# A change to a kernel

A Trainium2 kernel in raw Bass. Each change is traced through the code before it is run; then its result is given, and at the end why.

## The inputs

From the reference program:

~~~python
D_MODEL = 1024
BATCH = 1
SEQ = 256
DEPTH = 1
GRID_W = 64
CTX_LEN = 256
N_HEADS = 8
N_KV_HEADS = 2
HEAD_DIM = 128
ROPE_THETA = 10000.0
Q_BLOCK = 128
CONV_DIM = 512
CONV_WIDTH = 31
FFN_DIM = 2816
FFN_CONV_WIDTH = 3
EPS = 1e-6
Q_DIM = N_HEADS * HEAD_DIM
KV_DIM = N_KV_HEADS * HEAD_DIM
IN_DIM = Q_DIM + 2 * KV_DIM + 2 * CONV_DIM + 2 * D_MODEL
SPLITS = (Q_DIM, Q_DIM + KV_DIM, Q_DIM + 2 * KV_DIM, Q_DIM + 2 * KV_DIM + 2 * CONV_DIM)
CHUNK = 64
HEAD_DIM_2 = 64
H_SB = 8
H_CH = 8
W_SB = H_SB * HEAD_DIM_2
W_CH = H_CH * HEAD_DIM_2
MIX_WIDTH = W_SB + W_CH
LOOKBACK = 8
BAND = (LOOKBACK + 1) * CHUNK
REL_CLIP = 128
D_FF = 2816
PLE_DIM = 256
NEG_INF = -1e30
_drawn_inputs = setup_inputs
def setup_inputs(seed=0):
    out = dict(first_inputs(seed))
    for name, value in second_inputs(seed + 1).items():
        if name != "x":
            out[name + "_2"] = value
    return out
def setup_inputs(seed=0):
    import zlib
    import numpy as np
    out = dict(_drawn_inputs(seed))
    spreads = {}
    factors = {'ctx': 3.254,
     'norm1_g': 8.0,
     'q_norm_g': 8.0,
     'k_norm_g': 8.0,
     'conv_dw_b': 6.132,
     'conv_ln_g': 23.648,
     'conv_ln_b': 23.872,
     'norm2_g': 6.739,
     'ffn_dw_b': 8.0,
     'rel_bias_2': 7.431,
     'g_ffn2_pre_2': 2.803,
     'g_ffn2_post_2': 4.09,
     'g_ple_post_2': 3.073}
    for name, (base, spread) in spreads.items():
        noise = np.random.default_rng([zlib.crc32(name.encode()), seed]).standard_normal(out[name].shape)
        drawn = base * np.exp(spread * noise) if base else spread * noise
        out[name] = __import__('jax').numpy.asarray(drawn.astype(out[name].dtype))
    for name, factor in factors.items():
        out[name] = (out[name] * factor).astype(out[name].dtype)
    return out
~~~

## The kernel

This version passes the check below. Parts that the changes do not touch are left out, as marked.

~~~python
from contextlib import ExitStack
import numpy as np
import concourse.bass as bass
from concourse import mybir
P = 128
D = 1024
KD = D // P
T = 256
TT = T // P
HD = 128
NH = 8
NKV = 2
# ... lines 13 to 17 left out
KF = F // P
NPAIR = KF // 2
# ... lines 20 to 23 left out
CH = 2048
NR = 4
# ... lines 26 to 36 left out
_n = 0
for _name, _rows in VROWS:
# ... lines 39 to 49 left out
for _h in range(NH):
# ... lines 51 to 55 left out
    for _ in range(MOD_PER_HEAD[_h]):
# ... lines 57 to 63 left out
    if _h == 6:
        STAGES.append(("ln_bc", 0, 1))
STAGES += [("pv7", 0, 1), ("convout1", 1, 2)]
ROTATE3 = {f"g{_h}" for _h in range(NH)} | {f"pv{_h}" for _h in range(NH)}
ROTATE3 |= {"ln_mean", "ln_var", "ln_bc", "convout0", "convout1"}
STAGES += [("attnout0", 1, 1), ("attnout1", 1, 1), ("g1b", 0, 2), ("attnout2", 1, 1), ("attnout3", 1, 1)]
# ... lines 70 to 76 stand in the diff
STREAM = [_c for _c in STREAM if _c[0] not in _ahead and not _c[0].startswith("mod")]
_heads = [(_name, 0) for _name in _ahead[:2]]
for _h in range(NH):
    _heads += [(f"{_block}.{_k}", 0) for _head, _block, _k in MOD_AT if _head == _h] + [(_ahead[2 + _h], 0)]
STREAM[_at:_at] = _heads
for _name, _chunks in (("scale2", (("attnout1", 0), ("wout", 0), ("wout", 3), ("up0", 0))),
                       ("gate2", tuple(("down0", _j) for _j in range(4, 8)))):
    for _j, _chunk in enumerate(_chunks):
        STREAM.insert(STREAM.index(_chunk), (_name, _j))
POS = {_chunk: _c for _c, _chunk in enumerate(STREAM)}
TP = 4
# ... lines 88 to 95 stand in the diff
_s = _free = 0
for _name, _nc, _na in STAGES:
    SPLIT[_name], ACC[_name] = _s, len(BANK)
    if _name.startswith("mod"):
        BANK += [MOD_BANK] * _na
        continue
    _s += _nc - WHOLE.get(_name, 0)
# ... lines 103 to 112 stand in the diff
        BANK += [TP + 3, 0, 1, 2]
        _free = 3
        continue
# ... lines 116 to 126 left out
    _banks = 3 if _name in ROTATE3 else NR
    for _ in range(_na):
        BANK.append(_free)
        _free = (_free + 1) % _banks
# ... lines 131 to 137 stand in the diff
def before_in_bank(i):
    last = [next((n for n in range(i - 1, -1, -1) if b in banks_of(n)), None) for b in banks_of(i)]
    return sorted({n for n in last if n is not None})
TOKEN_STAGES = ("kv", "wout", "down0", "down1", "va", "vb", "wout2", "down2", "gate")
USED = []
_u = 0
for _name, _nc, _na in STAGES:
    if _name.startswith("mod"):
        continue
    if _name == "q":
        USED += [("q_used", 2), ("q_used", 3), ("acc_ready", ACC["q"] + 4)]
        continue
# ... lines 150 to 159 stand in the diff
                _u += 1
                USED.append(("chunk_used", _u))
        else:
            USED.append(("acc_ready", ACC[_name] + _na // _nc * (_j + 1)))
FREED = {}
def _freed(stage, sem, first):
    n = {st[0]: st[2] for st in STAGES}[stage]
    for j in range(n):
        FREED[ACC[stage] + j] = (sem, first + j)
for _name in MOD_BLOCKS[1:]:
    FREED[MOD_ACC[_name]] = ("mod_out", MOD_N[_name])
_freed("q", "q_norm", 1)
_freed("kv", "q_norm", 5)
for _j in range(4):
# ... lines 174 to 182 left out
for _j in range(4):
    _freed(f"attnout{_j}", "at_sum", _j + 1)
_freed("g1b", "g1b_done", 1)
_freed("wout", "res_y", 1)
# ... lines 187 to 193 stand in the diff
    _freed(_name, "qk2", 2 * _n + 1)
_freed("kb1", "qk2", 8)
_freed("va", "v2", 1)
_freed("vb", "v2", 3)
for _n in range(2):
# ... lines 199 to 208 stand in the diff
    return (w, 0, 8, c0, 256)
def deep(w, r, c0):
    return (w, r, 4, c0, 512)
# ... lines 212 to 227 left out
for _j in range(2):
    SOURCE[f"convout{_j}"] = [deep("w_conv_out", 0, 512 * _j)]
for _j in range(NH):
    SOURCE[f"g{_j}"] = [square("w_in", G0 + 256 * _j)]
for _b, _name in enumerate(MOD_BLOCKS[1:]):
    for _k in range(KD):
        SOURCE[f"{_name}.{_k}"] = [("w_mod", _k, 1, (_b + 1) * MB * MW, MB * MW)]
for _b, _name in enumerate(DOTS):
    SOURCE[_name] = [("w_mod", 0, KD, (4 + _b) * D + 2 * P * _j, 2 * P) for _j in range(4)]
for _j in range(4):
    SOURCE[f"attnout{_j}"] = [square("w_attn_out", 256 * _j)]
for _n, (_gate, _up) in enumerate(((("w_up", 0), ("w_up", F)), (("w_ffn1_gate_2", 0), ("w_ffn1_up_2", 0)),
                                   (("w_ffn2_gate_2", 0), ("w_ffn2_up_2", 0)))):
    SOURCE[f"up{_n}"] = [square(w, c0 + 256 * _j) for _j in range(NPAIR) for w, c0 in (_gate, _up)]
for _n, _name in enumerate(("w_down", "w_ffn1_down_2", "w_ffn2_down_2")):
# ... lines 243 to 247 left out
glu_sig conv_in conv_dve ln_c ln_sq ln_ve ln_r ln_diag ln_n ln_y ln_hi ln_lo
sc_ready nm_ready p_exp p_rec p_scaled pt_ps pt_done a_hi a_lo g_raw g_sig at_hi at_sum yb_done ya_done mg_full mg_hi mg_lo
diag g1b_done gate_out gate_in res_y res_x ss_half fin_half2 cv_act cv_dve glu_act g_sum up_sum h_full h_hi h_lo
# ... lines 251 to 257 stand in the diff
        def sb(name, shape, dt=F32, where=ctx):
            return where.enter_context(nc.sbuf_tensor(name, shape, dt))
        raw = [sb(f"raw{i}", [P, CH]) for i in range(NR)]
        whi = [sb(f"whi{i}", [P, CH], F32R) for i in range(NR)]
        wlo = [sb(f"wlo{i}", [P, CH], F32R) for i in range(NR)]
        X = sb("X", [P, TT, D])
        phx = ExitStack()
        XN = sb("XN", [P, TT, D], F32, phx)
        FULL = sb("FULL", [P, KD, T], F32, phx)
# ... lines 267 to 274 left out
        xs = sb("x_parts", [P, KD, 2 * T], F32R)
        xhi, xlo = xs[:, :, 0:T], xs[:, :, T:2 * T]
# ... lines 277 to 310 left out
        bc = sb("bc", [P, 3, D])
# ... lines 312 to 314 left out
        phi = sb("p_hi", [P, 2, T], F32R, ph2)
        plo = sb("p_lo", [P, 2, T], F32R, ph2)
        ph2.close()
        ph3 = ExitStack()
        qk2t = [sb(f"qk2_{n}", [P, H2 // 2, T], F32, ph3) for n in ("qa", "ka", "qb", "kb")]
# ... lines 320 to 323 left out
        acc = ctx.enter_context(nc.psum_tensor("acc", [P, 2 * NR, 512], F32))
        tp = acc[:, TP:TP + 4, :]
# ... lines 326 to 335 left out
        def vec(name, n, off=0):
            at = VAT[name] + off
            return vt[:, 0, at:at + n]
        def accb(i):
            return acc[:, BANK[i], :]
        def half(buf, t):
            flat = buf[:, :, :].rearrange("p a b -> p (a b)")
            return flat[:, t * 512:(t + 1) * 512]
# ... lines 344 to 348 left out
        for name, j in STREAM:
            block, _, k = name.partition(".")
# ... lines 351 to 366 left out
        def _(sp):
            def slot_free(c):
                if c >= NR:
                    sem, value = kind[c - NR]
# ... lines 371 to 380 left out
            sp.dma_start(vt[:, :, :], a["vecs"]).then_inc(s["vec_in"], 16)
# ... lines 382 to 394 left out
            sp.dma_start(consts[:, C_FIRST:C_END], a["consts"][:, C_FIRST:C_END]).then_inc(s["rest_in"], 16)
            ring(POS["u", 1])
            sp.dma_start(CTX, a["ctx"].rearrange("(t p) d -> p t d", p=P)).then_inc(s["ctx_in"], 16)
            for name, j in STREAM[POS["u", 2]:]:
# ... lines 399 to 404 left out
                def chunk_load(m, q):
                    sp.dma_start(raw[(c0 + q) % NR][:, :].rearrange("p (a n) -> p a n", a=1),
                                 stream[bass.ds(c0 + 4 * m + q, 1), :, :].rearrange("a p n -> p a n"))\
                        .then_inc(landed[(c0 + q) % NR], 16)
                for q in range(6):
                    slot_free(c0 + q)
# ... lines 411 to 417 stand in the diff
                sp.wait_ge(s["out_x"], j + 1)
                sp.dma_start(a["out"][t * P:(t + 1) * P, b * 512:(b + 1) * 512], X[:, t, b * 512:(b + 1) * 512])\
                    .then_inc(s["out_done"], 16)
            sp.wait_ge(s["out_done"], 16 * 2 * TT)
        @block.gpsimd
        def _(pool):
            n_chain = [0]
            def chain(ins):
                n_chain[0] += 1
                ins.then_inc(s["pool_chain"], 1)
                pool.wait_ge(s["pool_chain"], n_chain[0])
# ... lines 429 to 433 left out
            def power(out, sem):
                pool.tensor_tensor(out, out, minus_half.broadcast_to([P, out.shape[1]]), ALU.pow).then_inc(sem, 1)
            def rsqrt(out, in_, width, sem):
                chain(pool.tensor_scalar(out, in_, 1.0 / width, EPS, ALU.mult, ALU.add))
                power(out, sem)
# ... lines 439 to 465 left out
            def norm(n, tiles=(0, 1)):
# ... lines 467 to 503 left out
            def post(m, n=None):
                for t in range(TT):
                    pool.wait_ge(s["f_ss"], 2 * TT * m + 2 * t + 2)
                    chain(pool.tensor_scalar(fri[:, t:t + 1], fss2[:, 2 * t:2 * t + 1], fss2[:, 2 * t + 1:2 * t + 2],
                                             EPS, ALU.add, ALU.add))
                    power(fri[:, t:t + 1], s["f_ri"])
                    if n is not None:
                        norm(n, (t,))
# ... lines 512 to 540 left out
        def _(pe):
            def chunk_ready(n):
                pe.wait_ge(s["lo_done"], n + 1)
            def bank_free(i):
                for was in before_in_bank(i):
                    sem, value = FREED[was]
                    pe.wait_ge(s[sem], value)
            def product(out, xh, xl, wh, wl, x_stationary, start, stop):
                if x_stationary:
                    pe.matmul(out, xh, wh, start=start, stop=False)
                    pe.matmul(out, xh, wl, start=False, stop=False)
                    return pe.matmul(out, xl, wh, start=False, stop=stop)
                pe.matmul(out, wh, xh, start=start, stop=False)
                pe.matmul(out, wh, xl, start=False, stop=False)
                return pe.matmul(out, wl, xh, start=False, stop=stop)
# ... lines 556 to 639 left out
            def transpose_tokens(n, source, ready="xn_ready", first=None, tiles=range(KD), banks=range(TP, TP + 4)):
# ... lines 641 to 647 left out
            def x_ready(n, b):
                if n in EDGES:
                    pe.wait_ge(s["bx_lo"], 4 * EDGES[n] + b + 1)
                else:
                    pe.wait_ge(s["xlo"], 4 * ((1, 5).index(n)) + b + 1)
            def edge_transposes(n, t):
                pe.wait_ge(s["xn_ready"], TT * n + t + 1)
                for k in EDGE_ORDER:
                    mm = pe.transpose(acc[:, X_BANKS[n] + k // 2, (k % 2) * T + t * P:(k % 2) * T + (t + 1) * P],
                                      XN[:, t, k * P:(k + 1) * P], ident)
                    if k % 2:
                        mm.then_inc(s["bt_act" if k < KD // 2 else "bt_dve"], 1)
# ... lines 660 to 674 left out
            def whole_pair(name, n):
                whole_products(name, n, 0, 0, 0)
                whole_products(name, n, 0, 0, 1)
                whole_products(name, n, 1, 0, 0)
                edge_transposes(n, 1)
                whole_products(name, n, 1, 0, 1)
                for j in range(2):
                    for o in range(2):
                        whole_products(name, n, j, 1, o)
# ... lines 684 to 867 left out
            for j in range(4):
                si, i = SPLIT[f"attnout{j}"], ACC[f"attnout{j}"]
# ... lines 870 to 879 left out
                mm.then_inc(s["acc_ready"], 1)
                if j == 1:
                    pe.wait_ge(s["diag"], 1)
                    for b in range(2):
                        bank_free(ACC["g1b"] + b)
                        pe.matmul(accb(ACC["g1b"] + b), negone, half(XN, 2 + b), start=True, stop=True)\
                            .then_inc(s["acc_ready"], 1)
            def first_tile_of_up():
                pe.wait_ge(s["g1b_done"], 2)
                edge_transposes(2, 0)
# ... lines 890 to 902 stand in the diff
                            x_ready(norm, k // 2)
# ... lines 904 to 925 stand in the diff
            def ffn_down(n):
                token_stage(SPLIT[f"down{n}"], ACC[f"down{n}"], 11, 2, 2, [(hhi, hlo, 0), (hhi, hlo, 1)], KF,
# ... lines 928 to 934 stand in the diff
                edge_transposes(3 + n, 0)
            def before_chunk(n, c):
                pe.wait_ge(s["h_lo"], NPAIR * n + c + 1)
# ... lines 938 to 1072 left out
            mixed(0, 1, [(0, 1), (1, 1)]).then_inc(s["chunk_used"], 1)
            pe.wait_ge(s["b_z"], 2 * H2)
            transpose_tokens(5, MX, tiles=range(KD // 2, KD), banks=MIX_BANKS)
            mixed(1, 1, [(0, 1), (1, 1)]).then_inc(s["chunk_used"], 1)
# ... lines 1077 to 1080 left out
                      [(k, b) for b in range(2) for k in range(2)])
            for b in range(2):
                for c in (2, 3):
# ... lines 1084 to 1102 stand in the diff
                if c == 0:
                    bank_free(i)
                w = [r[si % NR][:, :].rearrange("p (k n) -> p k n", k=2) for r in (whi, wlo)]
# ... lines 1106 to 1110 left out
                if c == 3:
                    mm.then_inc(s["acc_ready"], 1)
            for c in range(4):
# ... lines 1114 to 1116 left out
                pe.wait_ge(s["xlo"], 4 * 2 + c + 1)
                for b in range(2):
                    gate_products(0, b, c)
            for b in range(2):
                for c in range(4):
                    if b == 0:
                        pe.wait_ge(s["xlo"], 4 * 3 + c + 1)
                    gate_products(1, b, c)
        @block.scalar
        def _(act):
            n_split = [0]
            def split(si_slot, raw_slot, landed_at, used):
                act.wait_ge(landed[raw_slot], landed_at)
                if used is not None:
                    act.wait_ge(s[used[0]], used[1])
                act.copy(whi[si_slot][:, :], raw[raw_slot][:, :]).then_inc(s["hi_done"], 1)
            chunk_of = [c for c, (what, _) in enumerate(kind) if what == "lo_done"]
            def splits_to(n):
                while n_split[0] < min(n, N_SPLIT):
                    si = n_split[0]
                    c = chunk_of[si]
                    split(si % NR, c % NR, 16 * (c // NR + 1), USED[si - NR] if si >= NR else None)
                    n_split[0] += 1
            def bank_ready(i):
                act.wait_ge(s["acc_ready"], i + 1)
            def x_hi(n, gain, shift, dst, banks=range(4)):
                for b in banks:
# ... lines 1144 to 1147 left out
                    else:
                        for k in (2 * b, 2 * b + 1):
                            ins = act.activation(dst[:, k, :], ps[:, (k % 2) * T:(k % 2 + 1) * T], ACT.Identity,
                                                 scale=gain[:, k:k + 1], bias=0.0 if shift is None else shift(k))
                    ins.then_inc(s["xhi"], 1)
            def edge_x(n, t, gain, shift=None):
                for k in range(KD // 2):
                    if k % 2 == 0:
                        act.wait_ge(s["bt_act"], 4 * EDGES[n] + 2 * t + k // 2 + 1)
                    at = (k % 2) * T + t * P
                    act.activation(FULL[:, k, t * P:(t + 1) * P], acc[:, X_BANKS[n] + k // 2, at:at + P],
                                   ACT.Identity, scale=gain[:, k:k + 1],
                                   bias=0.0 if shift is None else shift(k)).then_inc(s["xf_act"], 1)
            def edge_hi(n):
                for b in range(4):
                    act.wait_ge(s["xf_act" if b < 2 else "xf_dve"], 8 * EDGES[n] + 4 + 2 * (b % 2) + 2)
                    act.copy(xhi[:, 2 * b:2 * b + 2, :], FULL[:, 2 * b:2 * b + 2, :]).then_inc(s["bx_hi"], 1)
# ... lines 1165 to 1174 left out
            def first_x(k):
                act.wait_ge(s["affine1"], k + 1)
                act.activation(FULL[:, k, :], FULL[:, k, :], ACT.Identity, scale=gainA[:, 0, k:k + 1],
                               bias=modv[:, k, 0:1]).then_inc(s["x0"], 1)
# ... lines 1179 to 1190 left out
            act.activation(FULL[:, 0, :], acc[:, 0, 0:T], ACT.Identity, scale=gainA[:, 0, 0:1],
                           bias=modv[:, 0, 0:1]).then_inc(s["x0"], 1)
# ... lines 1193 to 1280 left out
            for h in range(NH):
# ... lines 1282 to 1307 left out
                if h == 6:
                    act.wait_ge(s["ln_n"], 1)
                    for k in range(KC):
                        ins = act.activation(QT[:, k, :], conv[:, k, :], ACT.Silu, scale=vec("conv_ln_g", 1, k),
                                             bias=vec("conv_ln_b", 1, k))
                    ins.then_inc(s["ln_y"], 1)
                    act.wait_ge(s["ln_y"], 1)
                    act.copy(cvt_hi[:, :, :], QT[:, 0:4, :]).then_inc(s["ln_hi"], 1)
# ... lines 1316 to 1318 left out
            act.activation(XN[:, 0, :], bc[:, 1, :], ACT.Sigmoid).then_inc(s["c_sig"], 1)
# ... lines 1320 to 1323 left out
            for j in range(4):
                i = ACC[f"attnout{j}"]
                bank_ready(i)
                act.copy(FULL[:, 2 * j:2 * j + 2, :], acc[:, BANK[i]:BANK[i] + 2, 0:T]).then_inc(s["at_hi"], 1)
                splits_to(SPLIT["attnout0"] + 4 + j)
                act.wait_ge(s["mg_full"], j + 1)
                act.copy(xhi[:, 2 * j:2 * j + 2, :], FULL[:, 2 * j:2 * j + 2, :]).then_inc(s["mg_hi"], 1)
                if j == 1:
                    act.wait_ge(s["ln_lo"], 1)
                    for b in range(2):
                        bank_ready(ACC["g1b"] + b)
                        act.copy(bc[:, 0, b * 512:(b + 1) * 512], accb(ACC["g1b"] + b)).then_inc(s["g1b_done"], 1)
            splits_to(SPLIT["wout"] + 4)
            edge_x(2, 0, gainA[:, 2, :], lambda k: mod2[:, 8 + k:9 + k])
            splits_to(SPLIT["up0"] + 2)
            edge_x(2, 1, gainA[:, 2, :], lambda k: mod2[:, 8 + k:9 + k])
# ... lines 1340 to 1347 stand in the diff
                          ("acc_ready", i + 2 + o + 1 + 4 * m))
                def pair(j, q, first, gate):
                    if n == 0:
                        for o in range(2):
                            w = 2 * j + o
                            act.activation(half(XN, q)[:, o * T:(o + 1) * T], gate[:, o * T:(o + 1) * T],
                                           ACT.Identity, scale=vt[:, 2, bass.ds(KF + w, 1)],
                                           bias=vt[:, 2, bass.ds(3 * KF + w, 1)]).then_inc(s["cv_act"], 1)
# ... lines 1356 to 1358 left out
                        act.activation(half(XN, 2 + q), half(XN, q), ACT.Gelu_apprx_tanh).then_inc(s["glu_act"], 1)
                    else:
                        act.activation(half(XN, 2 + q), gate, ACT.Silu).then_inc(s["glu_act"], 1)
                        if not first:
                            yield
                    if not first:
                        yield
# ... lines 1366 to 1379 stand in the diff
                n_split[0] = si + 24
            ffn_up(0)
            splits_to(SPLIT["up1"])
            def final_square(t, b):
                act.wait_ge(s["res_x"], 4 + 2 * t + b + 1)
                act.activation(xs[:, 2 * t + b, :], X[:, t, b * 512:(b + 1) * 512], ACT.Square,
                               scale=float(D) ** -0.5, accum_out=fin4[:, 2 * t + b:2 * t + b + 1])\
# ... lines 1387 to 1399 left out
            def post(m, name, tiles=(0, 1), parts=None):
                for j in range(2 * tiles[0], 2 * tiles[-1] + 2) if parts is None else parts:
                    i = ACC[name] + j
                    bank_ready(i)
                    act.activation(half(XN, j), accb(i), ACT.Square, scale=float(D) ** -0.5,
                                   accum_out=fss2[:, j:j + 1]).then_inc(s["f_ss"], 1)
# ... lines 1406 to 1472 left out
            def band_exp(h):
# ... lines 1474 to 1476 left out
                for t, (lo, hi) in enumerate(((0, P), (P, SC))):
                    ins = act.activation(bpt[:, h % 2, lo:hi], bz[:, h % 2, lo:hi], ACT.Exp, scale=-1.0,
                                         bias=bmax[:, 2 * h + t:2 * h + t + 1],
# ... lines 1480 to 1485 left out
            for pair in range(H2 // 2):
                for h in (2 * pair, 2 * pair + 1):
                    act.wait_ge(s["b_tps"], h + 1)
                    if h >= 2:
                        act.wait_ge(s["acc_ready"], ACC[f"band{pair - 1}"] + 1)
                    act.copy(bt[:, h % 2, :], tp[:, 2 + h % 2, 0:SC]).then_inc(s["b_t"], 1)
                if pair + 1 < H2 // 2:
                    band_exp(2 * pair + 2)
# ... lines 1494 to 1514 stand in the diff
            splits_to(SPLIT["gate"] + 4)
            gate_hi(1)
            for t in range(TT):
                for j in (2 * t, 2 * t + 1):
                    i = ACC["gate"] + j
                    bank_ready(i)
                    act.activation(half(XN, j), accb(i), ACT.Sigmoid).then_inc(s["gate_s"], 1)
                    act.wait_ge(s["e_y"], j + 1)
                    act.activation(MX[:, t, (j % 2) * 512:(j % 2 + 1) * 512], half(XN, j), ACT.Square,
                                   scale=float(D) ** -0.5, accum_out=fss2[:, j:j + 1]).then_inc(s["f_ss"], 1)
        @block.vector
        def _(dve):
            n_split, n_chain, n_shift = [0], [0], [0]
            def chain(ins):
                n_chain[0] += 1
                ins.then_inc(s["dve_chain"], 1)
                dve.wait_ge(s["dve_chain"], n_chain[0])
            chunk_of = [c for c, (what, _) in enumerate(kind) if what == "lo_done"]
            def split(slot, raw_slot, n):
                dve.wait_ge(s["hi_done"], n)
                dve.tensor_tensor(wlo[slot][:, :], raw[raw_slot][:, :], whi[slot][:, :], ALU.subtract)\
                    .then_inc(s["lo_done"], 1)
            def splits_to(n):
                while n_split[0] < min(n, N_SPLIT):
                    si = n_split[0]
                    split(si % NR, chunk_of[si] % NR, si + 1)
                    n_split[0] += 1
            def split_half(h):
                si = n_split[0]
# ... lines 1544 to 1551 left out
            def bank_ready(i):
                dve.wait_ge(s["acc_ready"], i + 1)
# ... lines 1554 to 1583 left out
            def edge_x(n, t, gain, shift=None):
                for k in range(KD // 2, KD):
                    if k % 2 == 0:
                        dve.wait_ge(s["bt_dve"], 4 * EDGES[n] + 2 * t + k // 2 - 1)
                    at = (k % 2) * T + t * P
                    to, at = FULL[:, k, t * P:(t + 1) * P], acc[:, X_BANKS[n] + k // 2, at:at + P]
                    if shift is None:
                        ins = dve.tensor_scalar(to, at, gain[:, k:k + 1], None, ALU.mult)
                    else:
                        ins = dve.tensor_scalar(to, at, gain[:, k:k + 1], shift(k), ALU.mult, ALU.add)
                    ins.then_inc(s["xf_dve"], 1)
            def edge_lo(n):
                for b in range(4):
                    dve.wait_ge(s["bx_hi"], 4 * EDGES[n] + b + 1)
                    dve.tensor_tensor(xlo[:, 2 * b:2 * b + 2, :], FULL[:, 2 * b:2 * b + 2, :],
                                      xhi[:, 2 * b:2 * b + 2, :], ALU.subtract).then_inc(s["bx_lo"], 1)
# ... lines 1600 to 1603 left out
            def mod_out(block):
# ... lines 1605 to 1607 left out
                bias = vec("b_mod", 16, 16 * n)
# ... lines 1609 to 1624 left out
            def first_out(k):
                dve.wait_ge(s["mod_ps"], k + 1)
                by_part = modv[:, :, :].rearrange("p (q k) c -> p q k c", q=2)
                bias = vec("b_mod", 16).rearrange("p (q k c) -> p q k c", q=2, c=1)
# ... lines 1629 to 1842 left out
            def residual(name, t, b, gate, first):
# ... lines 1844 to 1846 left out
                dve.tensor_tensor(XN[:, t, at], accb(i), bc[:, gate, at], ALU.mult).then_inc(s["res_y"], 1)
                dve.wait_ge(s["res_y"], n)
                dve.tensor_tensor(X[:, t, at], X[:, t, at], XN[:, t, at], ALU.add).then_inc(s["res_x"], 1)
                dve.wait_ge(s["res_x"], n)
            def half_square(t, b, junk, v, eps, part, sem, out, done):
                if b:
                    dve.wait_ge(s[sem], t + 1)
                    dve.tensor_tensor_reduce(junk, v, v, 1.0 / D, part[:, t:t + 1], ALU.mult, ALU.add,
                                             out[:, t:t + 1]).then_inc(s[done], 1)
                else:
                    dve.tensor_tensor_reduce(junk, v, v, 1.0 / D, eps, ALU.mult, ALU.add,
                                             part[:, t:t + 1]).then_inc(s[sem], 1)
            dve.wait_ge(s["g1b_done"], 2)
            for t in range(TT):
# ... lines 1861 to 1864 left out
                if t == 0:
# ... lines 1866 to 1868 left out
                    chain(dve.scalar_tensor_tensor(gainA[:, 2, :], mod2[:, 16:24], 1.0, vec("norm2_g", 8), ALU.add,
                                                   ALU.mult))
                scale_tokens(2, t, X)
                edge_x(2, t, gainA[:, 2, :], lambda k: mod2[:, 8 + k:9 + k])
# ... lines 1873 to 1879 stand in the diff
                def taps(j, q, gate):
                    for tap, (dst, sr) in enumerate((((1, T), (0, T - 1)), ((0, T - 1), (1, T)))):
                        for o in range(2):
# ... lines 1883 to 1891 left out
                def low_part(j, q):
                    dve.wait_ge(s["h_hi"], pairs + j + 1)
                    dve.tensor_tensor(hlo[:, bass.ds(2 * j, 2), :], half(FULL, q).rearrange("p (o n) -> p o n", o=2),
                                      hhi[:, bass.ds(2 * j, 2), :], ALU.subtract).then_inc(s["h_lo"], 1)
                def add_halves(a, m, dst, sem):
                    dve.wait_ge(s["acc_ready"], a + 4 * m + 1)
                    parts = acc[:, BANK[a]:BANK[a] + 2, :].rearrange("p o (a n) -> p o n a", a=2)
                    dve.tensor_reduce(dst.rearrange("p (o n) -> p o n", o=2), parts, AX, ALU.add)\
# ... lines 1900 to 1911 stand in the diff
                        g, u = i + 2 + 2 * q, i + 3 + 2 * q
                        add_halves(g, m, half(FULL, 2 + q), "g_sum")
                        ahead(m, 2 * q)
                        if n == 0:
# ... lines 1916 to 1922 stand in the diff
                        low_part(j, q)
                n_split[0] = si + 24
            ffn_up(0)
            dve.wait_ge(s["h_full"], NPAIR)
# ... lines 1927 to 1933 left out
            def final_gain(t, b):
                at = slice(b * 512, (b + 1) * 512)
                dve.tensor_tensor(XN[:, t, at], X[:, t, at], bc[:, 2, at], ALU.mult).then_inc(s["fin_g"], 1)
# ... lines 1937 to 1963 left out
            def post(m, name, t, gain, factor, meanwhile=None):
                dve.wait_ge(s["fgain"], 16 * (m + 2))
                for b in range(2):
                    i = ACC[name] + 2 * t + b
                    dve.wait_ge(s["f_ss"], 2 * TT * m + 2 * t + b + 1)
                    dve.scalar_tensor_tensor(XN[:, t, b * 512:(b + 1) * 512], accb(i), factor,
                                             bc[:, gain, b * 512:(b + 1) * 512], ALU.mult, ALU.mult)\
                        .then_inc(s["f_y"], 1)
                if meanwhile is not None:
                    meanwhile()
                dve.wait_ge(s["f_ri"], TT * m + t + 1)
                dve.wait_ge(s["f_y"], 4 * m + 2 * t + 2)
                dve.scalar_tensor_tensor(X[:, t, :], XN[:, t, :], fri[:, t:t + 1], X[:, t, :], ALU.mult, ALU.add)\
                    .then_inc(s["f_x"], 1)
# ... lines 1978 to 2048 left out
            def group_scale(i, sem):
                dve.wait_ge(s["mx_ri"], i + 1)
                for t in range(TT):
                    at = MX[:, t, i * W2:(i + 1) * W2]
                    dve.tensor_scalar(at, at, mri[:, 2 * i + t:2 * i + t + 1], None, ALU.mult).then_inc(s[sem], 1)
# ... lines 2054 to 2076 left out
                dve.tensor_tensor_reduce(junk[:, 0:T], at, at, 1.0 / W2, mssh[:, t:t + 1], ALU.mult, ALU.add,
                                         mss[:, TT + t:TT + t + 1]).then_inc(s["mx_ss"], 1)
                dve.wait_ge(s["mx_ss"], TT + t + 1)
# ... lines 2080 to 2105 stand in the diff
            post(2, "down2", 1, 2, 0.5)
            splits_to(SPLIT["gate"] + 4)
            gate_lo(1)
            dve.wait_ge(s["f_x"], 6)
            dve.wait_ge(s["fgain"], 16 * 5)
# ... lines 2111 to 2117 stand in the diff
                    continue
                dve.wait_ge(s["f_ri"], TT * 3 + t + 1)
                for b in range(2):
                    at = slice(b * 512, (b + 1) * 512)
                    dve.wait_ge(s["out_y"], 2 * t + b + 1)
                    dve.scalar_tensor_tensor(X[:, t, at], half(FULL, 2 * t + b), fri[:, t:t + 1], X[:, t, at],
                                             ALU.mult, ALU.add).then_inc(s["out_x"], 1)
# ... lines 2125 to 2136 left out
        at = ang[t * P:(t + 1) * P]
# ... lines 2138 to 2196 left out
~~~

## The check

Each version is built for the chip and then run in the instruction-level simulator with its race detector on. The run must end, and the outputs must be finite and agree with the reference within bounds. A version can fail by a data race, a semaphore race, a deadlock, NaN or inf, wrong values, a read of memory that it has not written, or a refusal by the build. The simulator fills memory that was never written with NaN and refuses most reads of bytes that still belong to an earlier tile.

## Change 1, to the kernel above

~~~diff
--- before.py
+++ after.py
@@ -70,7 +70,7 @@
 STAGES += [("wout", 4, 4), ("up0", 22, 22), ("down0", 11, 4), ("up1", 22, 22), ("down1", 11, 4)]
 STAGES += [("qa", 2, 2), ("ka", 2, 2), ("va", 2, 2), ("vb", 2, 2), ("stick0", 0, 1), ("qb", 2, 2), ("kb0", 1, 1),
            ("stick1", 0, 1), ("kb1", 1, 1), ("band0", 0, 1), ("band1", 0, 1), ("band2", 0, 1), ("band3", 0, 1),
-           ("wout2", 4, 4), ("up2", 22, 22), ("proj", 1, 0), ("down2", 11, 4), ("gate", 4, 4)]
+           ("wout2", 4, 4), ("proj", 1, 4), ("up2", 22, 22), ("down2", 11, 4), ("gate", 4, 4)]
 STREAM = [(_name, _j) for _name, _nc, _ in STAGES for _j in range(_nc)]
 _ahead = ["g1", "g2"] + [f"g{_h}" for _h in range(3, NH)] + ["convout0", "convout1", "attnout0"]
 _at = STREAM.index(("g0", 0)) + 1
@@ -88,8 +88,9 @@
 UP_BANKS = {"up0": (0, TP), "up1": (TP, 0), "up2": (0, TP)}
 X_BANKS = {2: TP, 3: 0, 4: TP, 6: TP}
 MIX_BANKS = (2, 3, TP, TP + 1)
-WHOLE = {"q": 1, "up0": 2, "up1": 2, "up2": 2, "qa": 2}
-UP_FIRST = {"up0": 2, "up1": TP, "up2": 2}
+WHOLE = {"q": 1, "up0": 2, "up1": 2, "qa": 2}
+UP_FIRST = {"up0": (2, 3), "up1": (TP, TP + 1), "up2": (2, 0)}
+SUMS = {0: 0, 1: NPAIR - 1, 2: 2 * (NPAIR - 1) + 1}
 EDGES = {2: 0, 3: 1, 4: 2, 6: 3}
 EDGE_ORDER = (0, 1, 4, 5, 2, 3, 6, 7)
 SPLIT, ACC, BANK = {}, {}, []
@@ -103,10 +104,10 @@
     if _name == "g0" or _name == "attnout0" or _name.startswith("down"):
         _free = 0
     if _name in UP_BANKS:
-        BANK += [UP_FIRST[_name], UP_FIRST[_name] + 1]
+        BANK += UP_FIRST[_name]
         BANK += [UP_BANKS[_name][_j // 2 % 2] + 2 * (_j % 2) for _j in range(2, _na)]
         continue
-    if _name == "down0":
+    if _name in ("down0", "down2", "gate"):
         BANK += [TP + _j for _j in range(_na)]
         continue
     if _name == "u":
@@ -131,7 +132,7 @@
 N_SPLIT = _s
 MOD_N = {"modB": KD + 1}
 MOD_ACC = {"modB": ACC[f"modB.{KD - 1}"]}
-UP_ACC = {ACC[_name] + _j for _name in UP_BANKS for _j in range(2, 22)}
+UP_ACC = {ACC[_name] + _j for _name in UP_BANKS for _j in range(WHOLE.get(_name, 0), 22)}
 UP_ACC |= {ACC[f"attnout{_j}"] for _j in range(4)}
 def banks_of(i):
     return (BANK[i], BANK[i] + 1) if i in UP_ACC else (BANK[i],)
@@ -150,10 +151,7 @@
     _runs = 1
     for _j in range(WHOLE.get(_name, 0), _nc):
         _per = _nc // _runs
-        if _name == "proj":
-            _u += 1
-            USED.append(("chunk_used", _u))
-        elif _name in TOKEN_STAGES:
+        if _name in TOKEN_STAGES:
             if _j % _per == _per - 1:
                 USED.append(("acc_ready", ACC[_name] + _na // _runs * (_j // _per + 1)))
             else:
@@ -187,7 +185,8 @@
 _freed("down0", "res_y", 5)
 for _n in range(3):
     for _j in range(22):
-        FREED[ACC[f"up{_n}"] + _j] = ("up_sum", (NPAIR - 1) * _n + _j // 2) if _j > 1 else ("h_full", NPAIR * _n + 1)
+        FREED[ACC[f"up{_n}"] + _j] = ("h_full", NPAIR * _n + 1) if _j < WHOLE.get(f"up{_n}", 0) else \
+            ("up_sum", SUMS[_n] + _j // 2)
 for _n, _name in enumerate(("down1", "wout2", "down2")):
     _freed(_name, "f_y", 4 * _n + 1)
 for _n, _name in enumerate(("qa", "ka", "qb", "kb0")):
@@ -199,10 +198,11 @@
     _freed(f"stick{_n}", "stick_o", _n + 1)
 for _n in range(H2 // 2):
     _freed(f"band{_n}", "band_o", _n + 1)
+_freed("proj", "pw_done", 1)
 _freed("gate", "gate_s", 1)
 for _name in ("wout", "down0", "down1", "wout2", "down2", "gate"):
     assert BANK[ACC[_name]] % 2 == 0, _name
-for _first, _next in (("wout", "up0"), ("down0", "up1"), ("down1", "qa"), ("wout2", "up2")):
+for _first, _next in (("wout", "up0"), ("down0", "up1"), ("down1", "qa"), ("wout2", "proj")):
     assert BANK[ACC[_first]] == BANK[ACC[_next]], _next
 U0, G0 = NH * HD + 2 * NKV * HD, NH * HD + 2 * NKV * HD + 2 * CD
 def square(w, c0):
@@ -251,7 +251,7 @@
 fin_sq fin_ss fin_ss2 fin_ri fin_g fin_x f_ss f_ri f_y f_x fgain
 qk2 v2 z_ps z_abs z_exp z_ln sp_raw sp_ready sp_hi sp_lo tri_r arg_ready a_raw a_ready stick_o
 b_ps b_z b_exp b_tps b_t band_o mx_ss mx_half mx_ri mx_scaled
-p_ps pt_hi pt_lo pw_done gate_s e_y out_y out_x dve_chain pool_chain out_done""".split()
+p_ps pt_hi pt_lo pw_done pw_moved x6_act gate_s e_y out_y out_x dve_chain pool_chain out_done""".split()
 def build(nc, a):
     ctx = ExitStack()
     with ctx:
@@ -411,7 +411,7 @@
                     chunk_load(0, q)
                 with sp.Fori(0, 4) as m:
                     for q in range(4):
-                        sp.wait_ge(s["lo_done"], SPLIT[name] + 4 * m + q + 1)
+                        sp.wait_ge(s["lo_done"], SPLIT[name] + 2 - WHOLE.get(name, 0) + 4 * m + q + 1)
                         chunk_load(m, 6 + q)
             for j in range(2 * TT):
                 t, b = j // 2, j % 2
@@ -890,13 +890,31 @@
             token_stage(SPLIT["wout"], ACC["wout"], 4, 2, 2, x_tiles, KD,
                         lambda c: pe.wait_ge(s["mg_lo"], c + 1), tail=4, hook=first_tile_of_up)
             def ffn_up(n):
-                si, i = SPLIT[f"up{n}"], ACC[f"up{n}"] + 2
+                si, i = SPLIT[f"up{n}"] + 2 - WHOLE.get(f"up{n}", 0), ACC[f"up{n}"] + 2
+                def high_products(j, norm=None):
+                    pe.wait_ge(s["hi_done"], si - 2 + j + 1)
+                    bank_free(i - 2 + j)
+                    w = whi[(si - 2 + j) % NR][:, :].rearrange("p (k n) -> p k n", k=KD)
+                    for k in range(KD):
+                        if norm is not None and k % 2 == 0:
+                            x_ready(norm, k // 2)
+                        for o in range(2):
+                            pe.matmul(acc[:, BANK[i - 2 + j] + o, :], w[:, k, o * P:(o + 1) * P], xs[:, k, :],
+                                      start=(k == 0), stop=False)
+                def low_products(j):
+                    chunk_ready(si - 2 + j)
+                    w = wlo[(si - 2 + j) % NR][:, :].rearrange("p (k n) -> p k n", k=KD)
+                    for k in range(KD):
+                        for o in range(2):
+                            mm = pe.matmul(acc[:, BANK[i - 2 + j] + o, T:2 * T], w[:, k, o * P:(o + 1) * P],
+                                           xhi[:, k, :], start=False, stop=(k == KD - 1))
+                    mm.then_inc(s["acc_ready"], 1)
                 def chunk(m, q, norm=None):
-                    pe.wait_ge(s["hi_done"], si + 4 * m + q + 1)
+                    pe.wait_ge(s["lo_done"], si + 4 * m + q + 1)
                     if isinstance(m, int):
                         bank_free(i + q)
                     else:
-                        pe.wait_ge(s["up_sum"], (NPAIR - 1) * n + 2 * m + q // 2 - 1)
+                        pe.wait_ge(s["up_sum"], SUMS[n] + 2 * m + q // 2 - 1)
                     w = [r[(si + q) % NR][:, :].rearrange("p (k n) -> p k n", k=KD) for r in (whi, wlo)]
                     for k in range(KD):
                         if norm is not None and k % 2 == 0:
@@ -904,22 +922,26 @@
                         for o in range(2):
                             pe.matmul(acc[:, BANK[i + q] + o, :], w[0][:, k, o * P:(o + 1) * P], xs[:, k, :],
                                       start=(k == 0), stop=False)
-                    pe.wait_ge(s["lo_done"], si + 4 * m + q + 1)
-                    for k in range(KD):
                         for o in range(2):
                             mm = pe.matmul(acc[:, BANK[i + q] + o, T:2 * T], w[1][:, k, o * P:(o + 1) * P],
                                            xhi[:, k, :], start=False, stop=(k == KD - 1))
                     mm.then_inc(s["acc_ready"], 1)
-                whole_pair(f"up{n}", (2, 3, 6)[n])
+                if n < 2:
+                    whole_pair(f"up{n}", (2, 3)[n])
+                else:
+                    high_products(0, 6)
+                    high_products(1)
+                    low_products(0)
+                    low_products(1)
                 for q in range(4):
-                    chunk(0, q, (2, 3, 6)[n] if q == 0 else None)
+                    chunk(0, q, (2, 3)[n] if n < 2 and q == 0 else None)
                 with pe.Fori(1, 5) as m:
                     for q in range(4):
                         chunk(m, q)
             def gate_transposes(t):
                 pe.wait_ge(s["f_x"], 4 + t + 1)
                 for k in range(KD):
-                    mm = pe.transpose(tp[:, k // 2, (k % 2) * T + t * P:(k % 2) * T + (t + 1) * P],
+                    mm = pe.transpose(acc[:, k // 2, (k % 2) * T + t * P:(k % 2) * T + (t + 1) * P],
                                       X[:, t, k * P:(k + 1) * P], ident)
                     if k % 2:
                         mm.then_inc(s["xt_ps"], 1)
@@ -928,7 +950,7 @@
                             lambda c: before_chunk(n, c), tail=2 if n == 2 else 4, hook=lambda: after_down(n))
             def after_down(n):
                 if n == 2:
-                    pe.wait_ge(s["pw_done"], 4)
+                    pe.wait_ge(s["up_sum"], SUMS[2] + NPAIR - 1)
                     gate_transposes(0)
                     return
                 pe.wait_ge(s["up_sum"], (n + 1) * (NPAIR - 1))
@@ -1084,19 +1106,27 @@
                     mm = mixed(c, 1, [(0, b), (1, b)])
                     if b == 1 and c == 2:
                         mm.then_inc(s["chunk_used"], 1)
+            w_proj = [r[SPLIT["proj"] % NR][:, :].rearrange("p (k n) -> p k n", k=2) for r in (whi, wlo)]
+            def proj_products(t, b, k):
+                i = ACC["proj"] + 2 * t + b
+                if k == 0:
+                    bank_free(i)
+                mm = product(accb(i), phi[:, k, t * P:(t + 1) * P], plo[:, k, t * P:(t + 1) * P],
+                             w_proj[0][:, k, b * 512:(b + 1) * 512], w_proj[1][:, k, b * 512:(b + 1) * 512], True,
+                             k == 0, k == 1)
+                if k == 1:
+                    mm.then_inc(s["acc_ready"], 1)
+            chunk_ready(SPLIT["proj"])
+            for k in range(2):
+                proj_products(0, 0, k)
             edge_transposes(6, 0)
+            for t, b in ((0, 1), (1, 0)):
+                for k in range(2):
+                    proj_products(t, b, k)
+            proj_products(1, 1, 0)
+            edge_transposes(6, 1)
+            proj_products(1, 1, 1)
             ffn_up(2)
-            si = SPLIT["proj"]
-            chunk_ready(si)
-            pe.wait_ge(s["up_sum"], 3 * (NPAIR - 1) - 1)
-            w = [r[si % NR][:, :].rearrange("p (k n) -> p k n", k=2) for r in (whi, wlo)]
-            for k in range(2):
-                for t in range(TT):
-                    for b in range(2):
-                        mm = product(tp[:, 2 * t + b, :], phi[:, k, t * P:(t + 1) * P], plo[:, k, t * P:(t + 1) * P],
-                                     w[0][:, k, b * 512:(b + 1) * 512], w[1][:, k, b * 512:(b + 1) * 512], True,
-                                     k == 0, k == 1)
-            mm.then_inc(s["chunk_used"], 1)
             ffn_down(2)
             def gate_products(t, b, c):
                 i, si = ACC["gate"] + 2 * t + b, SPLIT["gate"] + c
@@ -1340,8 +1370,7 @@
             edge_hi(2)
             splits_to(SPLIT["up0"] + 4)
             def ffn_up(n):
-                si, i, c = SPLIT[f"up{n}"], ACC[f"up{n}"], POS[f"up{n}", 0]
-                assert n_split[0] == si + 4
+                si, i, c = SPLIT[f"up{n}"] + 2 - WHOLE.get(f"up{n}", 0), ACC[f"up{n}"], POS[f"up{n}", 0]
                 pairs = NPAIR * n
                 def ahead(m, o):
                     split((si + o) % NR, (c + 2 + o) % NR, 16 * ((c + 2 + o) // NR + 2 + m),
@@ -1366,14 +1395,20 @@
                     act.wait_ge(s["h_full"], pairs + j + 1)
                     act.copy(hhi[:, bass.ds(2 * j, 2), :],
                              half(FULL, q).rearrange("p (o n) -> p o n", o=2)).then_inc(s["h_hi"], 1)
-                act.wait_ge(s["acc_ready"], i + 1)
-                for _ in pair(0, 1, True, accb(i)):
-                    pass
+                if n < 2:
+                    act.wait_ge(s["acc_ready"], i + 1)
+                    for _ in pair(0, 1, True, accb(i)):
+                        pass
+                else:
+                    act.wait_ge(s["g_sum"], SUMS[n])
+                    for o, _ in enumerate(pair(0, 1, False, half(FULL, 3))):
+                        splits_to(si + 3 + o)
+                assert n_split[0] == si + 4
                 with act.Fori(0, 5) as m:
                     for q in range(2):
                         if n == 0:
                             ahead(m, 2 * q)
-                        act.wait_ge(s["g_sum"], (NPAIR - 1) * n + 2 * m + q + 1)
+                        act.wait_ge(s["g_sum"], SUMS[n] + 2 * m + q + 1)
                         for o, _ in enumerate(pair(2 * m + q + 1, q, False, half(FULL, 2 + q))):
                             if n or o:
                                 ahead(m, 2 * q + o)
@@ -1494,21 +1529,47 @@
                     band_exp(2 * pair + 3)
             splits_to(SPLIT["wout2"] + 4)
             x_hi(5, vec("g_out_sb_2", 8), None, xhi, range(2, 4))
+            splits_to(SPLIT["proj"] + 1)
             post(1, "wout2", (0,))
+            splits_to(SPLIT["up2"] + 1)
             post(1, "wout2", (1,))
-            edge_x(6, 0, vec("g_ffn2_pre_2", 8))
             splits_to(SPLIT["up2"] + 2)
-            edge_x(6, 1, vec("g_ffn2_pre_2", 8))
-            edge_hi(6)
+            def x6(k, t, sem):
+                act.activation(FULL[:, k, t * P:(t + 1) * P],
+                               acc[:, X_BANKS[6] + k // 2, (k % 2) * T + t * P:(k % 2) * T + (t + 1) * P],
+                               ACT.Identity, scale=vec("g_ffn2_pre_2", 1, k), bias=0.0).then_inc(s[sem], 1)
+            def x6_hi(b):
+                act.copy(xhi[:, 2 * b:2 * b + 2, :], FULL[:, 2 * b:2 * b + 2, :]).then_inc(s["bx_hi"], 1)
+            def proj_out(t):
+                for b in range(2):
+                    bank_ready(ACC["proj"] + 2 * t + b)
+                    act.copy(bc[:, 0, b * 512:(b + 1) * 512] if t == 0 else half(XN, b),
+                             accb(ACC["proj"] + 2 * t + b)).then_inc(s["pw_done"], 1)
+            for k in EDGE_ORDER:
+                if k % 2 == 0:
+                    act.wait_ge(s["bt_act" if k < KD // 2 else "bt_dve"], 4 * EDGES[6] + k // 2 % 2 + 1)
+                x6(k, 0, "x6_act")
+            proj_out(0)
+            for b in range(4):
+                if b < 2:
+                    act.wait_ge(s["bt_act"], 4 * EDGES[6] + 2 + b + 1)
+                    for k in (2 * b, 2 * b + 1):
+                        x6(k, 1, "x6_act")
+                    act.wait_ge(s["x6_act"], 8 + 2 * b + 2)
+                else:
+                    act.wait_ge(s["xf_dve"], 8 * EDGES[6] + 2 * (b - 2) + 2)
+                x6_hi(b)
+            proj_out(1)
             splits_to(SPLIT["up2"] + 4)
             ffn_up(2)
+            act.wait_ge(s["pw_moved"], 2)
             splits_to(SPLIT["gate"] + 2)
             post(2, "down2", parts=(0, 1, 2))
             def gate_hi(t):
                 for b in range(4):
                     act.wait_ge(s["xt_ps"], 4 * (3 + t) + b + 1)
                     act.copy(xhi[:, 2 * b:2 * b + 2, t * P:(t + 1) * P],
-                             tp[:, b, :].rearrange("p (k n) -> p k n", k=2)[:, :, t * P:(t + 1) * P])\
+                             acc[:, b, :].rearrange("p (k n) -> p k n", k=2)[:, :, t * P:(t + 1) * P])\
                         .then_inc(s["xhi"], 1)
             gate_hi(0)
             post(2, "down2", parts=(3,))
@@ -1873,7 +1934,7 @@
             edge_lo(2)
             splits_to(SPLIT["up0"] + 3)
             def ffn_up(n):
-                si, i, c = SPLIT[f"up{n}"], ACC[f"up{n}"], POS[f"up{n}", 0]
+                si, i, c = SPLIT[f"up{n}"] + 2 - WHOLE.get(f"up{n}", 0), ACC[f"up{n}"], POS[f"up{n}", 0]
                 pairs = NPAIR * n
                 def ahead(m, o):
                     split((si + o) % NR, (c + 2 + o) % NR, si + o + 5 + 4 * m)
@@ -1900,12 +1961,25 @@
                         .then_inc(s[sem], 1)
                 if n == 0:
                     taps(0, 1, accb(i))
-                splits_to(si + 4)
-                dve.wait_ge(s["glu_act"], pairs + 1)
-                dve.wait_ge(s["acc_ready"], i + 2)
-                dve.wait_ge(s["bx_lo"], 4 * EDGES[(2, 3, 6)[n]] + 4)
-                dve.tensor_tensor(half(FULL, 1), accb(i + 1), half(XN, 3), ALU.mult).then_inc(s["h_full"], 1)
-                low_part(0, 1)
+                if n < 2:
+                    splits_to(si + 4)
+                    dve.wait_ge(s["glu_act"], pairs + 1)
+                    dve.wait_ge(s["acc_ready"], i + 2)
+                    dve.wait_ge(s["bx_lo"], 4 * EDGES[(2, 3)[n]] + 4)
+                    dve.tensor_tensor(half(FULL, 1), accb(i + 1), half(XN, 3), ALU.mult).then_inc(s["h_full"], 1)
+                    low_part(0, 1)
+                else:
+                    dve.wait_ge(s["bx_lo"], 4 * EDGES[6] + 4)
+                    splits_to(si + 1)
+                    add_halves(i, 0, half(FULL, 3), "g_sum")
+                    splits_to(si + 2)
+                    add_halves(i + 1, 0, half(FULL, 1), "up_sum")
+                    dve.wait_ge(s["glu_act"], pairs + 1)
+                    dve.wait_ge(s["up_sum"], SUMS[n])
+                    dve.tensor_tensor(half(FULL, 1), half(FULL, 1), half(XN, 3), ALU.mult).then_inc(s["h_full"], 1)
+                    splits_to(si + 3)
+                    low_part(0, 1)
+                    splits_to(si + 4)
                 with dve.Fori(0, 5) as m:
                     for q in range(2):
                         j = 2 * m + q + 1
@@ -1916,7 +1990,7 @@
                             taps(j, q, half(FULL, 2 + q))
                         add_halves(u, m, half(FULL, q), "up_sum")
                         dve.wait_ge(s["glu_act"], pairs + j + 1)
-                        dve.wait_ge(s["up_sum"], (NPAIR - 1) * n + 2 * m + q + 1)
+                        dve.wait_ge(s["up_sum"], SUMS[n] + 2 * m + q + 1)
                         dve.tensor_tensor(half(FULL, q), half(FULL, q), half(XN, 2 + q), ALU.mult)\
                             .then_inc(s["h_full"], 1)
                         ahead(m, 2 * q + 1)
@@ -2080,26 +2154,39 @@
             group_scale(1, "xn_ready")
             splits_to(SPLIT["wout2"] + 4)
             x_lo(5, vec("g_out_sb_2", 8), None, xhi, xlo, range(2, 4))
+            splits_to(SPLIT["proj"] + 1)
             post(1, "wout2", 0, 1, 1.0)
             norm_tile(5, 0, "f_x", TT + 1)
-            post(1, "wout2", 1, 1, 1.0, lambda: edge_x(6, 0, vec("g_ffn2_pre_2", 8)))
+            post(1, "wout2", 1, 1, 1.0)
             norm_tile(5, 1, "f_x", TT + 2)
-            edge_x(6, 1, vec("g_ffn2_pre_2", 8))
-            edge_lo(6)
-            splits_to(SPLIT["up2"] + 3)
+            def x6(b):
+                dve.wait_ge(s["bt_dve"], 4 * EDGES[6] + 2 + b - 1)
+                for k in (2 * b, 2 * b + 1):
+                    dve.tensor_scalar(FULL[:, k, P:T], acc[:, X_BANKS[6] + k // 2, (k % 2) * T + P:(k % 2) * T + T],
+                                      vec("g_ffn2_pre_2", 1, k), None, ALU.mult).then_inc(s["xf_dve"], 1)
+            def x6_lo(b):
+                dve.wait_ge(s["bx_hi"], 4 * EDGES[6] + b + 1)
+                dve.tensor_tensor(xlo[:, 2 * b:2 * b + 2, :], FULL[:, 2 * b:2 * b + 2, :],
+                                  xhi[:, 2 * b:2 * b + 2, :], ALU.subtract).then_inc(s["bx_lo"], 1)
+            x6(2)
+            x6_lo(0)
+            x6(3)
+            for b in range(1, 4):
+                x6_lo(b)
+            splits_to(SPLIT["up2"] + 2)
             ffn_up(2)
             splits_to(SPLIT["down2"] + 4)
-            dve.wait_ge(s["chunk_used"], USED[SPLIT["proj"]][1])
+            dve.wait_ge(s["pw_done"], 4)
             dve.wait_ge(s["h_lo"], 3 * NPAIR)
-            for q in range(4):
-                dve.tensor_copy(half(FULL, q), tp[:, q, :]).then_inc(s["pw_done"], 1)
+            for b in range(2):
+                dve.tensor_copy(half(FULL, 2 + b), half(XN, b)).then_inc(s["pw_moved"], 1)
             splits_to(SPLIT["gate"] + 2)
             def gate_lo(t):
                 for b in range(4):
                     dve.wait_ge(s["xhi"], 4 * (2 + t) + b + 1)
                     at = slice(t * P, (t + 1) * P)
                     dve.tensor_tensor(xlo[:, 2 * b:2 * b + 2, at],
-                                      tp[:, b, :].rearrange("p (k n) -> p k n", k=2)[:, :, at],
+                                      acc[:, b, :].rearrange("p (k n) -> p k n", k=2)[:, :, at],
                                       xhi[:, 2 * b:2 * b + 2, at], ALU.subtract).then_inc(s["xlo"], 1)
             post(2, "down2", 0, 2, 0.5)
             gate_lo(0)
@@ -2111,7 +2198,8 @@
             for j in range(2 * TT):
                 t, at = j // 2, slice(j % 2 * 512, (j % 2 + 1) * 512)
                 dve.wait_ge(s["gate_s"], j + 1)
-                dve.tensor_tensor(half(XN, j), half(XN, j), half(FULL, j), ALU.mult).then_inc(s["e_y"], 1)
+                dve.tensor_tensor(half(XN, j), half(XN, j), bc[:, 0, at] if t == 0 else half(FULL, j), ALU.mult)\
+                    .then_inc(s["e_y"], 1)
                 dve.wait_ge(s["e_y"], j + 1)
                 dve.tensor_tensor(half(FULL, j), half(XN, j), bc[:, 1, at], ALU.mult).then_inc(s["out_y"], 1)
                 if j % 2 == 0:
~~~

### Trace

1. Hunks in order.
- STAGES: `proj` moves ahead of `up2` and gets 4 accumulators.
- `up2` leaves WHOLE; `UP_FIRST["up2"]=(2,0)`; SUMS = {0:0, 1:10, 2:21} (NPAIR=11).
- `down2` and `gate` take banks 4-7.
- UP_ACC covers all 22 `up2` accumulators (two banks each).
- USED for `proj` takes the generic branch; FREED gains `proj` on `pw_done`; bank assert `wout2`/`proj`; new semaphores `pw_moved`, `x6_act`.
- SP, ACT, DVE, PE offsets `+ 2 - WHOLE`.
- PE: `high_products`, `low_products`, `chunk` waits `lo_done` first; `gate_transposes` into banks 0-3; `after_down(2)` waits `up_sum`; `proj_products` between the edge transposes.
- ACT: `x6`, `x6_hi`, `proj_out` (writes `bc[:,0]`, XN halves 0,1), first pair through `g_sum`.
- DVE: `x6`, `x6_lo`, first pair by `add_halves`, copy XN 0,1 to FULL 2,3, final product reads `bc[:,0]`.

2. Banks. Old `gate_transposes` used banks 4-7 while `down2` took `_free=0`, banks 0-3. `wout2` took 4 banks in rotation; the assert `BANK[wout2]==BANK[next]` holds for any four-bank rotation, now with `proj` next. The old assert gave BANK[wout2]=UP_FIRST["up2"]=2, so `wout2` is 2,3,0,1 and `proj` is 2,3,0,1. The assert holds. X_BANKS[6]=4, so edge transposes stay in 4-7, clear of `proj`. `up2`: j0 banks 2,3; j1 banks 0,1; j2 4,5; j3 6,7; j4 0,1; j5 2,3; j20 0,1; j21 2,3.

3. Sum counts. n=0 gives 10, n=1 brings 20, the first pair of n=2 makes 21=SUMS[2], the loop ends at 31. FREED of `up2` j is `up_sum` 21+j//2: j0,j1 at 21, when both `add_halves` have run in DVE order. PE loop m=1, q=0 is j=6 (banks 4,5), last used by j2, pair 1, `up_sum` 22; wait 21+2+0-1=22. m=4, q=3 is j=21: 21+8+1-1=29, previous j17 needs 21+8=29. `after_down(2)` waits 31, the last sum, before banks 0-3 are overwritten. `down2` banks 4-7 follow j18, j19 through `bank_free`. The counts agree.

4. Splits. With S=SPLIT["up2"], si=S+2, proj is S-1. ACT `splits_to(S)` needs USED[S-5], a `wout2` chunk 0 `chunk_used`, issued early. S+1 and S+2 need chunks 1 and 2 of `wout2`. `splits_to(S+4)` splits S+2 (USED of wout2 chunk 3, acc+4) and S+3 (USED of proj, `acc_ready` ACC+4), both met after `proj_out(1)`. S+4 needs j0 ready, S+5 j1. The `pair` generator yields twice for n=2, so `splits_to(si+3)`, `splits_to(si+4)`; the assert holds. DVE: split S-1 before `post`, S and S+1 after `x6_lo`, S+2, add, S+3, add, S+4, `low_part`, S+5. PE `low_products(0)` waits `lo_done` S+1, available after `x6_lo`. DVE's `splits_to(si+3)` needs ACT's first yield split, which follows the Silu and precedes `act.wait_ge(h_full)`; `h_full` is incremented before it. `low_part` waits `h_hi`, whose copy follows the second yield, needing only j1 ready. No cycle appears. `USED[...]` for `gate` chunk counts shift by one with `_u`; the PE's proj increment is removed too, which matches.

5. `bank_free(proj)`: proj(0,0) bank 2 waits `f_y` 5, DVE `post` t=0. proj(1,0) bank 0 waits `f_y` 7, proj(1,1) `f_y` 8, from `post` t=1, which no longer depends on edge work. `high_products(0)` waits `pw_done` 1,2; `high_products(1)` waits 3,4, from `proj_out(1)`, which follows `x6_hi(3)` and needs only proj(1,1). proj(1,1) k=0 and k=1 straddle transposes in banks 4-7, so bank 1's written-bits stay intact. In `high_products` j0 and j1 keep separate banks.

6. Edge semaphores. EDGES[6]=3. Tile 0: `bt_act` 13,14 and `bt_dve` 13,14; ACT waits 12+k//2%2+1: k=0→13, k=4→`bt_dve` 13, k=2→14, k=6→14. Correct. Tile 1: `bt_act` 15,16; DVE b=2 waits 12+2+1=15, b=3 16. `xf_dve` stands at 24 before; ACT waits 26, 28 against four increments. `x6_act`: 8, then 10, 12. Correct.

7. PSUM collision at tile 1: do the PE's tile-1 transposes write banks 4-7 while ACT still reads tile 0 out of them? `edge_transposes(6, 1)` waits only `xn_ready` 14, raised after DVE's `norm_tile(5, 1, ...)`. In the old code DVE's tile-0 reads of banks 6,7 sat inside `post(1,"wout2",1,...)`, before that norm, and ACT's reads of banks 4,5 came after `post(1,"wout2",(1,))`; whatever ordered those was in `whole_products` or `norm_tile`, both left out. `norm_tile` presumably goes through ACT or Pool; its body is not printed. In the new code PE's printed waits between the two transposes are `bank_free` for proj (`f_y` 6,7,8) and `xn_ready`. `f_y` 7,8 depend on ACT's `f_ss` from `post(1,"wout2",(1,))`, which ACT issues before the `x6(k,0)` loop. DVE's new path to `xn_ready` 14 waits on `f_ss`, `f_ri`, `f_y`, `f_x`; none of the printed waits names `x6_act`, a new semaphore waited on only by ACT. So nothing printed orders ACT's eight `x6(k,0)` reads of banks 4-7 against the PE writes of tile 1 into the other columns of those banks. The Trainium skill, "PSUM — Partial Sum Buffer", states that two engines in one bank and quadrant collide even on disjoint columns. Likewise DVE's `x6(2)` reads bank 6 after `bt_dve` 15 with no order against ACT's `x6(4,0)`, `x6(5,0)` reading bank 6; the same page counts read against read. No ACT instruction is printed between the split and the `x6` loop or inside it that could feed `xn_ready`, so ordering through an ACT increment after `x6(k,0)` is excluded up to `pw_done`, `x6_act`. Old ACT order was `edge_x(6,0)` then `splits_to(up2+2)`. New order puts the split ahead of `x6`.

8. `x6_hi(2)`, `x6_hi(3)` read FULL tile-0 columns written by ACT's own `x6(4..7,0)`; the earlier wait `x6_act` 10 covers all eight. Closed.

9. `proj_out(0)` writes `bc[:,0]`; the last printed readers (`residual`, gate 0) lie far earlier, and `post` uses gains 1, 2. It follows `acc_ready` of proj. Whether an `fgain` DMA rewrites `bc[:,0]` is in lines left out. `proj_out(1)` writes XN halves 0,1, tile 0, read by tile-0 transposes, which complete before `bt` waits passed on ACT. For n=2 `pair` writes only halves 2,3, so 0,1 survive until DVE's copy; ACT's `post(2)` waits `pw_moved` 2. DVE's `post(2,...,0)` writes XN tile 0 after `f_ss`, which follows `pw_moved`. FULL 2,3 are overwritten after `h_lo` 33; ACT's Silu read precedes `glu_act`. Ordered.

10. `gate` in banks 4-7 follows `down2` via `f_y` 9-12. `gate_transposes(1)` into banks 0-3 waits `f_x` 6; DVE's `gate_lo(0)` precedes `post` t=1 and follows `xhi`, so tile-0 reads come first in the chain.

11. Weighing: counts, banks and split order close, and no deadlock shows. The open place is step 7: ACT's tile-0 reads of banks 4-7 have no printed edge to PE's tile-1 transposes or DVE's `x6`. The columns are disjoint, so a detector going by bytes alone would let it through with right values, and `norm_tile` is unseen. The missing order holds on every schedule, so a bank-conflict race is the forecast, with a pass the alternative.

Verdict before the run: it fails with a data race (chance of passing: 42 in 100).

### Result

The version failed with a data race.

~~~text
PsumBankConflict: PSUM bank conflict (core 0): PE WRITE(acc) and the earlier Activation READ(acc) both use PSUM bank 4, partitions 0-31, and nothing orders them: the earlier instruction is Activation instruction #465 and engine PE is only synchronized with Activation instructions through #462.
Prior Instruction I-6253 : ACT Activation out=[dt.float32@FULL_set+256:[[2048, 128], [1, 128]]] in=[dt.float32@acc_set+2304:[[4096, 128], [1, 128]], 0, dt.float32@vt_set+41:[[384, 128], [1, 1]], 0] func=ActivationFunctionType.Identity  update:S[x6_act]++1
Current Instruction I-4489 :  PE Matmult wait:S[xn_ready]>=14 out=[dt.float32@acc_set+2176:[[4096, 128], [1, 128]]] in=[dt.float32@consts_set:[[1160, 128], [1, 128]], dt.float32@XN_set+1024:[[2048, 128], [1, 128]]] start_tensor_calc=True stop_tensor_calc=True is_transpose=True tile_size=(128, 128) tile_position=(0, 0) 
~~~

## Trying a fix

Step 7 found this fault. The `xn_ready` 14 transpose writes bank 4 (`acc_set+2176`, tile 1, k=0), while ACT #465, `x6(1, 0, "x6_act")`, reads `acc_set+2304`. A repair needs a PE wait for all eight tile-0 reads, which also orders DVE's `x6` through `bt_dve` 15.

~~~diff
--- before.py
+++ after.py
@@ -1125,4 +1125,5 @@
                     proj_products(t, b, k)
             proj_products(1, 1, 0)
+            pe.wait_ge(s["x6_act"], KD)
             edge_transposes(6, 1)
             proj_products(1, 1, 1)
~~~

The wait at `x6_act` 8 covers tile 0 in banks 4 to 7. Increments 9 to 12 follow `bt_act` 15 and 16, so they come after this wait and cannot race with it. ACT's first eight reads need only `edge_transposes(6, 0)` and earlier work, so no cycle appears. The remaining risk is a later fault in the new `up2` pair, the moved gate banks or a left-out line. Chance of passing: 82 in 100.

The patched version passed the check.

The pass confirms that one PE wait before the tile-1 transposes closes the reported conflict, and no second fault showed; the patched version was not run on a chip. The patch cures the fault and keeps the change. Its count of 8 gives up a possible overlap: the transposes and reads both follow `EDGE_ORDER`, so bank 4 alone would need `x6_act` 2. The try's "A repair needs a PE wait" is too strict: a wait for `x6_act` 8 on an engine whose later increment leads to `xn_ready` 14 would order the transposes too, provided it closes no cycle.

## Why change 1 failed

Two engines in one PSUM bank and quadrant need an order even at disjoint columns, by the message and the Trainium skill, "PSUM — Partial Sum Buffer". Before the change, the transposes stood in `whole_pair` behind three `whole_products` calls, which likely carried the order; their body is not printed. On a chip, overlapping accesses would raise `PSUM_COLLISION`, status 1004, and mostly give the reader wrong data.

The trace in hindsight. Step 7 decided it: no PE wait names `x6_act` before the tile-1 transposes.

Step 7's second pair, DVE's `x6(2)` with "no order against ACT's `x6(4,0)`, `x6(5,0)`", is true of the failing version, but it follows from the same missing wait. `bt_dve` 15 comes from the tile-1 transposes, so the patched version orders that pair too.

Step 9 is unsupported in "`post` uses gains 1, 2": the printed calls do, but `post(0, ...)` is left out. Its "gate 0" for `residual` is unsupported too, since the calls of `residual` are left out.

These rested on left-out lines or guesses: step 2 (`wout2` banks, inferred from the old assert), step 4 (`chunk_used` counts), step 7 (`norm_tile`), and step 9 (`fgain`).

The result settles that `norm_tile` supplies no such order and that the checker asks for an order within a PSUM bank even where the bytes are disjoint.

To carry over. When a change moves PE writes out of a helper or moves an engine's PSUM reads onto a new semaphore, list every bank shared between two token tiles and find the chain of waits, direct or through other engines, that leads from the last read of the earlier tile in that bank to the PE write of the later one. Disjoint columns in one bank and quadrant do not separate two engines.
